# A change to a kernel

A Trainium2 kernel in Tile. Each change is traced through the code before it is run; then its result is given, and at the end why.

## The inputs

From the reference program:

~~~python
D_MODEL = 2048
BATCH = 1
SEQ = 256
DEPTH = 1
DEC_BATCH = 8
DEC_SEQ = 8
PAST_LEN = 2048
PAGE_SIZE = 128
D_MIX = 2 * D_MODEL
GATE_WIDTH = D_MIX // 2
GATE_HEADS = 16
GATE_HEAD_DIM = GATE_WIDTH // GATE_HEADS
CHUNK = 128
SSM_WIDTH = D_MIX - GATE_WIDTH
SSM_HEAD_DIM = 64
SSM_HEADS = SSM_WIDTH // SSM_HEAD_DIM
SSM_GROUPS = 4
SSM_STATE = 128
SSM_CONV = 4
SSM_CHUNK = 128
SSM_CONV_DIM = SSM_WIDTH + 2 * SSM_GROUPS * SSM_STATE
IN_DIM = 2 * GATE_WIDTH + SSM_WIDTH + SSM_CONV_DIM + SSM_HEADS
D_FF = 11 * D_MODEL // 4
FFN_CONV = 3
EPS = 1e-6
kernel_name = "hybrid_chunkmlp_ssd_convffn_step"
_drawn_inputs = setup_inputs
def setup_inputs(seed: int = 0) -> dict:
    key = jax.random.key(seed)
    ks = jax.random.split(key, 32)
    nrm = jax.random.normal
    f32 = jnp.float32
    dt0 = jnp.exp(jax.random.uniform(ks[12], (DEPTH, SSM_HEADS), f32, np.log(1e-3), np.log(1e-1)))
    return {
        "x_prompt": nrm(ks[0], (BATCH, SEQ, D_MODEL), f32),
        "x_sample": nrm(ks[1], (DEC_BATCH, DEC_SEQ, D_MODEL), f32),
        "state_ssm": 0.1 * nrm(ks[2], (DEPTH, DEC_BATCH, SSM_HEADS, SSM_HEAD_DIM, SSM_STATE), f32),
        "state_ssm_conv": nrm(ks[3], (DEPTH, DEC_BATCH, SSM_CONV - 1, SSM_CONV_DIM), f32),
        "state_ffn_conv": nrm(ks[4], (DEPTH, DEC_BATCH, FFN_CONV - 1, 2 * D_FF), f32),
        "norm_mix_pre": 1.0 + 0.1 * nrm(ks[5], (DEPTH, D_MODEL), f32),
        "w_in": nrm(ks[6], (DEPTH, D_MODEL, IN_DIM), f32) * D_MODEL ** -0.5,
        "gate_ln_g": 1.0 + 0.1 * nrm(ks[7], (DEPTH, GATE_WIDTH), f32),
        "gate_ln_b": 0.01 * nrm(ks[8], (DEPTH, GATE_WIDTH), f32),
        "gate_w_s": nrm(ks[9], (DEPTH, GATE_HEADS, CHUNK, CHUNK), f32) * CHUNK ** -0.5,
        "gate_b_s": 1.0 + 0.1 * nrm(ks[10], (DEPTH, GATE_HEADS, CHUNK), f32),
        "ssm_conv_w": nrm(ks[11], (DEPTH, SSM_CONV, SSM_CONV_DIM), f32) * SSM_CONV ** -0.5,
        "ssm_conv_b": 0.01 * nrm(ks[13], (DEPTH, SSM_CONV_DIM), f32),
        "ssm_dt_bias": dt0 + jnp.log(-jnp.expm1(-dt0)),
        "ssm_a_log": jnp.log(jax.random.uniform(ks[14], (DEPTH, SSM_HEADS), f32, 1.0, 16.0)),
        "ssm_d": 1.0 + 0.1 * nrm(ks[15], (DEPTH, SSM_HEADS), f32),
        "ssm_norm_w": 1.0 + 0.1 * nrm(ks[16], (DEPTH, SSM_WIDTH), f32),
        "w_out": nrm(ks[17], (DEPTH, D_MIX, D_MODEL), f32) * D_MIX ** -0.5,
        "norm_mix_post": 1.0 + 0.1 * nrm(ks[18], (DEPTH, D_MODEL), f32),
        "norm_ffn_pre": 1.0 + 0.1 * nrm(ks[19], (DEPTH, D_MODEL), f32),
        "ffn_w_up": nrm(ks[20], (DEPTH, D_MODEL, 2 * D_FF), f32) * D_MODEL ** -0.5,
        "ffn_conv_w": nrm(ks[21], (DEPTH, FFN_CONV, 2 * D_FF), f32) * FFN_CONV ** -0.5,
        "ffn_conv_b": 0.01 * nrm(ks[22], (DEPTH, 2 * D_FF), f32),
        "ffn_w_down": nrm(ks[23], (DEPTH, D_FF, D_MODEL), f32) * D_FF ** -0.5,
        "norm_ffn_post": 1.0 + 0.1 * nrm(ks[24], (DEPTH, D_MODEL), f32),
    }
def setup_inputs(seed=0):
    import zlib
    import numpy as np
    out = dict(_drawn_inputs(seed))
    spreads = {}
    factors = {'gate_ln_b': 5.747, 'ssm_conv_b': 3.861, 'ffn_conv_b': 6.964}
    for name, (base, spread) in spreads.items():
        noise = np.random.default_rng([zlib.crc32(name.encode()), seed]).standard_normal(out[name].shape)
        drawn = base * np.exp(spread * noise) if base else spread * noise
        out[name] = __import__('jax').numpy.asarray(drawn.astype(out[name].dtype))
    for name, factor in factors.items():
        out[name] = (out[name] * factor).astype(out[name].dtype)
    return out
~~~

## The kernel

This version passes the check below. Parts that the changes do not touch are left out, as marked.

~~~python
from contextlib import ExitStack, contextmanager, nullcontext
import concourse.bass as bass
import concourse.tile as tile
from concourse import mybir
from concourse._compat import with_exitstack
from concourse.masks import make_block_diagonal, make_identity, make_lower_triangular, make_upper_triangular
F32 = mybir.dt.float32
F32R = mybir.dt.float32r
I32 = mybir.dt.int32
AF = mybir.ActivationFunctionType
ALU = mybir.AluOpType
PSUM = bass.MemoryType.PSUM
DRAM = bass.MemoryType.DRAM
P = 128
NP = 256
NB, TS = 8, 8
NS = NB * TS
NT = NP + NS
D = 2048
KD = D // P
DFF = 5632
NF = DFF // P
NH = 32
EPS = 1e-6
EARLY = 10
D_COL = 4 * KD + 120 + 8 * NF
# ... lines 27 to 36 left out
):
    nc = tc.nc
    act, dve, pool, pe, sp = nc.scalar, nc.vector, nc.gpsimd, nc.tensor, nc.sync
    w_in, w_out, ffn_w_up, ffn_w_down = w_in[0], w_out[0], ffn_w_up[0], ffn_w_down[0]
    cp = ctx.enter_context(tc.tile_pool(name="cp", bufs=1))
    dr = ctx.enter_context(tc.tile_pool(name="dr", bufs=1, space=DRAM))
    wp = ctx.enter_context(tc.tile_pool(name="wp", bufs=3))
    tp = ctx.enter_context(tc.tile_pool(name="tp", bufs=2))
    mm = ctx.enter_context(tc.tile_pool(name="mm", bufs=4, space=PSUM))
    ms = ctx.enter_context(tc.tile_pool(name="ms", bufs=4, space=PSUM))
    def misc(name):
        return ms.tile([P, 512], F32, tag="ms", name=name)
    ident = cp.tile([P, P], F32, name="ident")
    with tc.high_priority(offset=200000):
        make_identity(nc, ident)
    ones = cp.tile([P, P], F32, name="ones")
    with tc.high_priority(offset=300000):
        dve.memset(ones, 1.0)
        ps = misc("early")
        for _ in range(EARLY):
            pe.matmul(ps[:, :P], ones, ones, start=True, stop=True)
    upper = cp.tile([P, P], F32, name="upper")
    later = cp.tile([P, P], F32, name="later")
    bd2 = cp.tile([P, P], F32, name="bd2")
    bsel = cp.tile([P, 4], F32, name="bsel")
    upper_s = cp.tile([P, NS], F32, name="upper_s")
    cmask = cp.tile([P, NB, 32], F32, name="cmask")
# ... lines 64 to 80 left out
    prm = cp.tile([P, cols.shape[1]], F32, name="prm")
    def col(i):
        return prm[:, i:i + 1]
    def first():
        return tc.high_priority(offset=200000)
    slab_load, split_after, both, rounded = [], [None], [], []
    def slab(src, half=0, begins=False):
        n = src.shape[2]
        with tc.high_priority(offset=100000):
            m = n * src.shape[1]
            if not half:
                both[:] = [wp.tile([P, 1024], F32 if i == 0 else F32R, tag=t, name=t, bufs=3) for i, t in enumerate(("wraw", "whi", "wlo"))]
# ... lines 93 to 101 left out
        def block(k, c, width=P):
            o = k * n + c * width
            return hi[:, o:o + width], lo[:, o:o + width]
        return block
    def by_tokens(ps, x, xs, w, halves, first, last, by_part=False):
        chunks = [(x[i][:, P * c:P * c + P], wi, ps[c][g], g) for c in range(2) for g in halves for i, wi in ((0, 0), (1, 0), (0, 1))]
        both_parts = [(xs, 0, ps[2][g], g) for g in halves]
        high = [(xs[:, :NS], 1, ps[2][g][:NS], g) for g in halves]
        if by_part:
            todo = [p for i in range(2) for p in chunks[i::3]] + both_parts + chunks[2::3] + high
        else:
            todo = chunks + [p for pair in (zip(high, both_parts) if last else zip(both_parts, high)) for p in pair]
        for at, (xi, wi, out, g) in enumerate(todo):
            begins, ends = (out.shape[0] == P and not any(p[2] is out for p in ps_) for ps_ in (todo[:at], todo[at + 1:]))
            made = pe.matmul(out, xi, w[g][wi], start=first and begins, stop=last and ends)
        part_last[:] = [made.ins]
    def banks(name):
        return [[pool_.tile([P, 512], F32, tag=tag, name=name) for _ in range(2)] for pool_, tag in ((mm, "mm"), (mm, "mm"), (ms, "ms"))]
    def accumulate(ps, w, xhi, xlo, first, last):
        whi, wlo = w
        made_so_far[0] += 3
        pe.matmul(ps, whi, xhi, start=first, stop=False)
        pe.matmul(ps, whi, xlo, start=False, stop=False)
        last_made[0] = pe.matmul(ps, wlo, xhi, start=False, stop=last).ins
        return last_made[0]
    def rows_of(w, k0, nk, c0, n):
        return w[k0 * P:(k0 + nk) * P, c0:c0 + n].rearrange("(k p) n -> p k n", p=P)
    hT, part_last = [None, None], []
    bg, side, due, made_so_far, last_made = [], [], {}, [0], [None]
    def advance(tasks, task):
        try:
            need = next(task) or (0, 0)
            due[task] = made_so_far[0] + need[0], need[1]
            return True
        except StopIteration:
            tasks.remove(task)
            return False
    def tick(room=10000):
        def may(task):
            at, least = due.get(task, (0, 0))
            return made_so_far[0] >= at and room >= least
        for task in list(side):
            if may(task):
                advance(side, task)
        while bg and may(bg[0]):
            if advance(bg, bg[0]):
                return
    def finish(task):
        while task in side:
            advance(side, task)
        while task in bg:
            advance(bg, bg[0])
    def project(w, c0, evac, width=512, spare=False, late=None, quiet=0, ready=None, after=None, ahead=1, rate=1, more=None, held=None):
        nb = width // P
        ps = [misc(f"ps_{c0}_{j}") if spare else mm.tile([P, 512], F32, tag="mm", name=f"ps_{c0}_{j}") for j in range(nb)]
# ... lines 157 to 204 left out
    def parts_of(nb):
        return (slice(0, P), slice(P, NT)) if nb == KD - 1 else (slice(0, NT),)
    def chunk_out(w, ck, hi, lo, begins, done=None, rate=1, apart=False):
        for nb in range(KD):
            if nb % 2 == 0:
                wb = slab(rows_of(w, 4 * ck, 4, P * nb, 256))
            ps = mm.tile([P, 512], F32, tag="mm", name=f"pd_{ck}_{nb}")
            for k in range(4):
                made = accumulate(ps[:, :NT], wb(k, nb % 2), hi[:, k, :], lo[:, k, :], k == 0, k == 3)
            with first():
                if begins:
                    act.copy(acc[:, nb, :], ps[:, :NT])
                else:
                    for ts in parts_of(nb) if apart else (slice(0, NT),):
                        added_last[:] = [dve.tensor_tensor(out=acc[:, nb, ts], in0=acc[:, nb, ts], in1=ps[:, ts], op=ALU.add).ins]
            if done is not None:
                done(nb)
            if nb % 2 == 1:
                for _ in range(rate):
                    tick()
        pd_last.append(made)
    def rsqrt_of(ss, scale, n, rows=P, tiles=None):
        v, r, t = tiles or (tp.tile([P, n], F32, tag=f"rs_{i}{n}", name=f"rs_{i}", bufs=b)[:rows] for i, b in (("v", 2), ("r", 3), ("t", 2)))
        dve.tensor_scalar(out=v, in0=ss, scalar1=scale, scalar2=EPS, op0=ALU.mult, op1=ALU.add)
        dve.tensor_scalar(out=r.bitcast(I32), in0=v.bitcast(I32), scalar1=-0.5, scalar2=float(0x5F3759DF),
                          op0=ALU.mult, op1=ALU.add)
        for _ in range(3):
            dve.scalar_tensor_tensor(out=t, in0=v, scalar=-0.5, in1=r, op0=ALU.mult, op1=ALU.mult)
            dve.tensor_tensor(out=t, in0=t, in1=r, op=ALU.mult)
            ins = dve.scalar_tensor_tensor(out=r, in0=t, scalar=1.5, in1=r, op0=ALU.add, op1=ALU.mult).ins
        rsqrt_ins.append(ins)
        return r
    rsqrt_ins, sums_ins, spread_ins, rooted, low, high = [], [], [], [], [], []
    def rsqrt_by_root(rest, ps, scale, rows=P):
        v = tp.tile([P, 3], F32, tag="rs_v3", name="rs_v")[:rows]
        r = tp.tile([P, 3], F32, tag="rs_r3", name="rs_r", bufs=3)[:rows]
        t = tp.tile([P, 3], F32, tag="rs_t3", name="rs_t")[:rows]
        s = tp.tile([P, 3], F32, tag="rs_s3", name="rs_s")[:rows]
# ... lines 243 to 251 left out
    def token_sums(*sqs):
        ps = misc("tsum")
        for c, o in enumerate((0, P, NT - P)):
            for i, sq in enumerate(sqs):
                ins = pe.matmul(ps[:, c:c + 1], sq[:, o:o + P], ones[:, 0:1], start=i == 0, stop=i == len(sqs) - 1).ins
        sums_ins.append(ins)
        return ps[:, 0:3]
    def spread(r, out=None):
        ps = misc("spread")
        for c, o in ((2, NT - P), (0, 0), (1, P)):
            spread_ins.append(pe.transpose(ps[:, o:o + P], r[:, c:c + 1].to_broadcast([P, P]), ident).ins)
        if out is not None:
            act.copy(out, ps[:, :NT])
        return ps[:, :NT]
    SN = NT // 32
    def partial_sums(total, to):
        turned = tp.tile([P, NT], F32, tag="pv", name="turned", bufs=4)
        dve.transpose(out=turned, in_=total)
        small = tp.tile([P, NT], F32, tag="pv", name="small", bufs=4)
        part = small[:, 0:SN]
        dve.tensor_reduce(out=part, in_=turned.rearrange("p (s f) -> p s f", f=32), axis=mybir.AxisListType.X, op=ALU.add)
        sp.dma_start(to, part)
        return small
    def root_by_vector(small, parts, scale, out):
        total, v, r, t = (small[:, SN * i:SN * i + SN] for i in range(1, 5))
        four = small[:, 5 * SN:9 * SN].rearrange("p (i s) -> p i s", i=4)
        for q in range(4):
            sp.dma_start(four[32 * q:32 * q + 32], parts.rearrange("(i t) s -> t i s", i=4))
        dve.tensor_reduce(out=total, in_=four.rearrange("p i s -> p s i"), axis=mybir.AxisListType.X, op=ALU.add)
        rsqrt_of(total, scale, SN, tiles=(v, r, t))
        dve.transpose(out=out.rearrange("p (s f) -> p s f", f=32), in_=r.unsqueeze(2).to_broadcast([P, SN, 32]))
    def add_square(total, x, begins, adder=pool, place=("sq", 2)):
        if begins:
            act.activation(total, x, AF.Square)
        else:
            sq = tp.tile([P, NT], F32, tag=place[0], name="sq", bufs=place[1])
            act.activation(sq, x, AF.Square)
            adder.tensor_tensor(out=total, in0=total, in1=sq, op=ALU.add)
    def squares_of(total):
        one, held = [], []
        def step(nb):
            if nb < KD - 3:
                add_square(total, acc[:, nb, :], nb == 0)
                if nb == 0:
                    act.activation(tp.tile([P, 1], F32, name="root_there", bufs=1), total[:, 0:1], AF.Sqrt)
                return
            with first():
                if nb < KD - 1:
                    held.append(misc("sq_ps")[:, :NT])
                else:
                    one.append(tp.tile([P, NT], F32, tag="sq", name="sq", bufs=2))
# ... lines 303 to 307 left out
    dacs_d = dr.tile([NH, NT + NS], F32, name="dacs_d")
    tot_d = dr.tile([NH, NB], F32, name="tot_d")
    s1_d, x1_d = ([dr.tile([P, 512], F32, name=f"{n}_d{g}") for g in range(3)] for n in ("s1", "x1"))
    b_d = dr.tile([NT, 512], F32, name="b_d")
    ssq_d = [dr.tile([P, NT // 32], F32, name=f"ssq_d{i}") for i in range(4)]
    hp = ctx.enter_context(tc.tile_pool(name="hp", bufs=1))
    hT[0] = hp.tile([P, KD, NT], F32R, tag="h_hi", name="h_hi")
    hT[1] = hp.tile([P, KD, NT], F32R, tag="h_lo", name="h_lo")
    r1 = hp.tile([P, NT], F32, name="r1")
    acc = hp.tile([P, KD, NT], F32, name="acc_mix")
    d_col = prm[:, D_COL:D_COL + 16]
    bias_bc = cp.tile([P, NH], F32, name="bias_bc")
    a_bc = cp.tile([P, NH], F32, name="a_bc")
    prm_at = dict(zip(("norm", "sc", "fw0", "fw1", "fw2", "fb"),
                      ((0, KD, 2 * KD, 3 * KD), (4 * KD, 4 * KD + 96), *((4 * KD + 120 + 2 * NF * i,) for i in range(4)))))
    sst = cp.tile([P, 24, NB, 3], F32, name="sst")
    behind_r1, func_ins = [], []
    def params():
        with tc.issue_after(slab_load[-1]):
            sp.dma_start(prm, cols)
            sp.dma_start(sst, sconv)
    def with_r1_there():
        there = tp.tile([P, 1], F32, name="r1_there")
        behind_r1.append(pool.tensor_copy(there, r1[:, 0:1]).ins)
    def scaled(ps, func, out):
        ev = tp.tile([P, NT], F32, tag="pv", name="ev", bufs=4)
        with first():
            dve.tensor_tensor(out=ev, in0=ps[:, :NT], in1=r1, op=ALU.mult)
        func_ins.append(act.activation(out, ev, func).ins)
    def split(hi, lo, x, scale=None):
        if scale is None:
            act.copy(hi, x)
            made = dve.tensor_tensor(out=lo, in0=x, in1=hi.bitcast(F32), op=ALU.subtract)
        else:
            high.append(act.activation(hi, x, AF.Copy, scale=scale).ins)
            made = dve.scalar_tensor_tensor(out=lo, in0=x, scalar=scale, in1=hi.bitcast(F32), op0=ALU.mult, op1=ALU.subtract)
        return made.ins
    def out_parts(pool_, name):
        return (pool_.tile([P, 4, NT], F32R, tag=f"{name}hi", name=f"{name}hi"),
                pool_.tile([P, 4, NT], F32R, tag=f"{name}lo", name=f"{name}lo"))
    TOK = ((0, P), (P, P), (NP, NS))
    def by_token(ps, x, c):
        pe.transpose(ps, x[:, P * c:P * c + P], ident)
    def to_tokens(x, rows):
        for o in range(0, NT, NS):
            t = tp.tile([P, NT], F32, tag="pv", name="turned", bufs=4)[:, :4 * NS].rearrange("p (r f) -> p r f", r=2)
            dve.transpose(out=t.rearrange("p r (j f) -> p r j f", j=4), in_=x[:, :, o:o + NS].rearrange("p j (r t) -> p r j t", t=32))
            for i in range(4):
                pool.dma_start(rows[o:o + NS, P * i:P * i + P].rearrange("(r t) f -> t r f", t=32), t[32 * i:32 * i + 32])
            yield
    def in_order(ap):
        return ap.rearrange("p (i j f) -> p j i f", j=4, f=32)
    def fourfold(out, x, i):
        act.copy(out.rearrange("p k (q t) -> p k q t", q=4), x[:, :, NP + 32 * i:NP + 32 * i + 32].unsqueeze(2).to_broadcast([P, 4, 4, 32]))
        return out
    with ExitStack() as mctx:
        op = mctx.enter_context(tc.tile_pool(name="op", bufs=1))
        bT = op.tile([P, 4, NT], F32, name="bT")
        cT = op.tile([P, 4, NT], F32, name="cT")
        pts = op.tile([P, 24, 3], F32, name="pts")
        LP = 347
        def conv_proj(c0, k0, out, *room):
            def evac(j, ps):
# ... lines 371 to 373 left out
                else:
                    pad = op.tile([P, LP], F32, tag="pad", name="pad", bufs=3)
# ... lines 376 to 383 left out
                t = op.tile([P, LP], F32, tag="cv", name="cv", bufs=2)
# ... lines 385 to 396 left out
        def heads_in(g, *room):
            xs = op.tile([P, 4, NT], F32, tag="xs", name="xs", bufs=2)
            conv_proj(X0 + 512 * g, 4 * g, lambda j: xs[:, j, :], *room)
            return xs
        dt = op.tile([P, 5, NH], F32, name="dt")
        sums = op.tile([P, 3, NH], F32, name="sums")
        dec = op.tile([P, 5, NH], F32, name="dec")
        ed = op.tile([P, 4, 4], F32, name="ed")
        tote = op.tile([P, NH, NB], F32, name="tote")
        ps_dt = []
        def dt_columns(s):
            with tc.high_priority(offset=100000):
                raw = wp.tile([P, 1024], F32, tag="wraw", name="wraw_dt", bufs=3)
                sp.dma_start(raw.rearrange("p (k n) -> p k n", n=P), rows_of(w_in, 8 * s, 8, DT0 - 96, P))
            dve.tensor_tensor(out=w_dt[:, 8 * s:8 * s + 8], in0=raw.rearrange("p (k n) -> p k n", n=P)[:, :, 96:],
                              in1=pre[:, 8 * s:8 * s + 8].unsqueeze(2).to_broadcast([P, 8, NH]), op=ALU.mult)
        def dt_products():
            ps_dt.append(misc("ps_dt"))
            for kt in range(KD):
                q = slice(32 * (kt % 4), 32 * (kt % 4) + 32)
                pe.matmul(ps_dt[0][q, :NT], w_dt[:, kt], xf[:, kt, :], start=kt < 4, stop=kt >= KD - 4, tile_position=(0, q.start))
        def steps():
            dtf = op.tile([P, NT + NS + 2 * P], F32, tag="dtf", name="dtf", bufs=1)
# ... lines 420 to 431 left out
            e = op.tile([P, 5, NH], F32, name="sp_e")
            q = dec
            z2 = tp.tile([P, NT], F32, tag="pv", name="sp_z2", bufs=4)[:, :5 * NH].rearrange("p (c h) -> p c h", c=5)
# ... lines 435 to 452 left out
            sums_of = op.tile([P, NT + NS + 2 * P], F32, tag="dtf", name="sums_of", bufs=1)
# ... lines 454 to 481 left out
            totc = op.tile([NH, NB], F32, name="totc")
# ... lines 483 to 497 left out
        with tc.tile_pool(name="gp", bufs=1) as gp:
            vt = gp.tile([P, 3, D], F32, name="vt")
# ... lines 500 to 503 left out
            wS = gp.tile([P, 4, NB, TS], F32, name="wS")
            pool.memset(wS[NS:], 0.0)
            held = gp.tile([P, 1], F32, name="held")
            def load_x(k, n):
                cs = slice(KD + NT * k if k else 0, KD + NT * (k + n))
                act.dma_start(flat[:, cs], xT[:, cs])
# ... lines 510 to 515 left out
            def x_ready(k0, nk):
                with tc.high_priority(offset=100000), tc.issue_after(rounded[0]) if rounded else nullcontext():
                    for kt in range(k0, k0 + nk):
                        x = xf[:, kt, :]
                        x_split.append(act.activation(hT[0][:, kt, :], x, AF.Copy, scale=pre[:, kt:kt + 1]).ins)
                        dve.scalar_tensor_tensor(out=hT[1][:, kt, :], in0=x, scalar=pre[:, kt:kt + 1],
                                                 in1=hT[0][:, kt, :].bitcast(F32), op0=ALU.mult, op1=ALU.subtract)
                        if kt % 2 == 0 and kt < 10:
                            with tc.issue_after(x_split[-1]):
                                load_x(kt + 6, 2)
                        for i in range(2):
                            dve.tensor_copy(xs_two[kt // 8][:, kt % 8, NS * i:NS * i + NS], hT[i][:, kt, NP:])
            def x_squares(kt):
                sq = acc[:, kt:kt + 2, :]
                act.activation(sq, xf[:, kt:kt + 2, :], AF.Square)
                if kt:
                    dve.tensor_tensor(out=acc[:, 0:2, :], in0=acc[:, 0:2, :], in1=sq, op=ALU.add)
            def root():
                dve.tensor_tensor(out=acc[:, 0, :], in0=acc[:, 0, :], in1=acc[:, 1, :], op=ALU.add)
                ps = misc("tsum")
                for c in range(2):
                    pe.matmul(ps[:, c:c + 1], acc[:, 0, P * c:P * c + P], ones[:, 0:1], start=True, stop=True)
                for h in range(2):
                    pe.matmul(ps[64 * h:64 * h + 64, 2:3], acc[:, 0, NP:NT], ones[:, 0:1], start=True, stop=True, tile_position=(0, 64 * h))
                return rsqrt_of(ps[:, 0:3], 1.0 / D, 3)
            w_dt = op.tile([P, 4, NT], F32, tag="xs", name="w_dt", bufs=2).rearrange("p j n -> p (j n)")[:, :KD * NH]\
                .rearrange("p (k n) -> p k n", n=NH)
            xs_two = [gp.tile([P, 4, NT], F32R, tag="vf", name="xs_two", bufs=2).rearrange("p j n -> p (j n)")[:, :8 * P]
                      .rearrange("p (k n) -> p k n", n=P) for _ in range(2)]
            for n in range(2):
# ... lines 546 to 585 left out
                with first():
                    for c, g in ((0, 0), (0, 1), (1, 0), (1, 1), (2, 0), (2, 1)):
                        at, src = slice(0, NS if c == 2 else P), ps[c][g]
                        if c == 2:
                            src = acc[:, 2 + 2 * g:4 + 2 * g, :].rearrange("p k n -> p (k n)")[:NS, :512]
# ... lines 591 to 596 left out
            def layer_norm():
                mv = gp.tile([P, 3, 2], F32, name="mv")
                pool.memset(mv, 1.0)
                for c, (o, n) in enumerate(TOK):
                    st = gp.tile([P, 4, 6], F32, tag="bn", name="bn", bufs=2)
                    for q in range(4):
                        dve.bn_stats(st[:n, q, :], vt[:n, c, 512 * q:512 * q + 512])
                    dve.bn_aggr(mv[:n, c, :], st[:n].rearrange("p a b -> p (a b)"))
                    yield
                lr = rsqrt_of(mv[:, :, 1], 1.0, 3)
                rows = []
                def load(q):
                    cs = slice(512 * q, 512 * q + 512)
                    for name, src in (("lg", gate_ln_g), ("lb", gate_ln_b)):
                        rows.append(gp.tile([P, 512], F32, tag=name, name=name, bufs=2))
                        with tc.issue_after(behind_r1[0]):
                            pool.dma_start(rows[-1], src[0:1, cs].broadcast_to([P, 512]))
                load(0)
                load(1)
                yield
                for q in range(4):
                    for c, (o, n) in enumerate(TOK):
                        v = vt[:n, c, 512 * q:512 * q + 512]
                        dve.scalar_tensor_tensor(out=v, in0=v, scalar=mv[:n, c, 0:1], in1=rows[2 * q][:n], op0=ALU.subtract, op1=ALU.mult)
                        dve.scalar_tensor_tensor(out=v, in0=v, scalar=lr[:n, c:c + 1], in1=rows[2 * q + 1][:n], op0=ALU.mult, op1=ALU.add)
                        if c == 2 and q < 2:
                            load(q + 2)
                        yield
                act.dma_start(o_v_p[0, 0].rearrange("t h d -> t (h d)"), vt[:, 1, :])
                act.dma_start(o_v_s[0].rearrange("b t h d -> (b t) (h d)"), vt[:NS, 2, :])
            def gate_up(g):
                uf = gp.tile([P, 4, NT], F32, tag="vf", name="uf", bufs=2)
                project(w_in, U0 + 512 * g, lambda j, ps: scaled(ps, AF.Gelu, uf[:, j, :]))
                return uf
            def gate_mix(g, uf, res):
                wT = gp.tile([P, 4, P], F32, tag="wT", name="wT", bufs=1)
                w8 = gp.tile([NS, 4, TS], F32, tag="w8", name="w8", bufs=1)
                bs = gp.tile([P, 4, P], F32, tag="bs", name="bs", bufs=1)
                with tc.issue_after(behind_r1[0]):
                    pool.dma_start(wT, gate_wT[:, 4 * g:4 * g + 4, :])
                    pool.dma_start(w8, gate_w8[:, 4 * g:4 * g + 4, :])
                    pool.dma_start(bs, gate_b_s[0:1, 4 * g:4 * g + 4, :].broadcast_to([P, 4, P]))
                yield
                with tc.issue_after(rsqrt_ins[1]):
                    dve.tensor_tensor(out=wT, in0=wT, in1=upper.unsqueeze(1).to_broadcast([P, 4, P]), op=ALU.mult)
                    for j in range(4):
                        dve.tensor_tensor(out=wS[:NS, j], in0=w8[:, j].unsqueeze(1).to_broadcast([NS, NB, TS]),
                                          in1=upper_s[:NS].rearrange("p (b t) -> p b t", b=NB), op=ALU.mult)
                yield
                hi, lo = out_parts(hp, "o")
                res += hi, lo
                for j in range(4):
                    fs = slice(512 * g + P * j, 512 * g + P * j + P)
                    ps = misc("sg")
                    for c in range(2):
                        pe.matmul(ps[:, P * c:P * c + P], vt[:, c, fs], wT[:, j, :], start=True, stop=True)
                    pe.matmul(ps[:, NP:NT], vt[:, 2, fs], wS[:, j].rearrange("p b t -> p (b t)"), start=True, stop=True)
                    s = tp.tile([P, NT], F32, tag="ev", name="s", bufs=2)
                    dve.tensor_tensor(out=s[:, :NP].rearrange("p (c t) -> p c t", c=2),
                                      in0=ps[:, :NP].rearrange("p (c t) -> p c t", c=2),
                                      in1=bs[:, j, :].unsqueeze(1).to_broadcast([P, 2, P]), op=ALU.add)
                    dve.tensor_tensor(out=s[:, NP:].rearrange("p (b t) -> p b t", b=NB),
                                      in0=ps[:, NP:NT].rearrange("p (b t) -> p b t", b=NB),
                                      in1=bs[:, j, :TS].unsqueeze(1).to_broadcast([P, NB, TS]), op=ALU.add)
                    dve.tensor_tensor(out=s, in0=s, in1=uf[:, j, :], op=ALU.mult)
                    split(hi[:, j, :], lo[:, j, :], s)
                    if j % 2:
                        yield
            normed = layer_norm()
            bg.append(normed)
            rooms = [gp.tile([P, 4, NT], F32, tag="vf", name="room", bufs=2) for _ in range(2)]
            conv_proj(B0, 16, lambda j: bT[:, j, :], rooms[0])
            conv_proj(C0, 20, lambda j: cT[:, j, :], rooms[1])
            bg.append(tasks)
            b_turned = to_tokens(bT, b_d)
            bg.append(b_turned)
            b_raw = op.tile([P, 4, NT], F32, tag="xs", name="b_raw", bufs=2).rearrange("p j n -> p (j n)")
# ... lines 674 to 676 left out
            finish(b_turned)
            for c in range(2):
                pool.dma_start(b_raw[:, 512 * c:512 * c + 512], b_d[P * c:P * c + P])
            for g in range(4):
                res = []
                mix = gate_mix(g, uf, res)
                bg.append(mix)
                if g < 3:
                    uf = gate_up(g + 1)
                    finish(mix)
                    chunk_out(w_out, g, *res, g == 0)
            finish(mix)
            hi, lo = res
        with tc.tile_pool(name="sd", bufs=1) as sd:
            btok = sd.tile([P, 2, 512], F32, name="btok")
            bsp = sd.tile([P, 2, 512], F32R, name="bsp")
            shared = op.tile([P, NT + NS + 2 * P], F32, tag="dtf", name="cb_cms", bufs=1)
            cb, cms = shared[:, :NT + NS], shared[:, NT + NS:].rearrange("p (b i) -> p b i", b=NB)
            pool.tensor_copy(cb[:NS, :NS], ident[:NS, :NS])
            pool.tensor_copy(cb[NS:, NT:], ident[NS:, NS:])
            for c in range(2):
                act.copy(btok[:, c].rearrange("p (j i f) -> p j i f", j=4, f=32), in_order(b_raw[:, 512 * c:512 * c + 512]))
            b4 = [sd.tile([P, 512], F32, tag=tag, name="b4", bufs=n) for tag, n in (("s1", 1), ("xde", 2))]
            for i in range(2):
                o = NP + 32 * i
                sp.dma_start(b4[i], b_d[o:o + 32].unsqueeze(0).broadcast_to([4, 32, 512]))
            def b_of_samples():
                for i in range(2):
                    act.copy(bsp[:, i].rearrange("p (j i f) -> p j i f", j=4, f=32), in_order(b4[i]))
                    for rs in (slice(32, 64), slice(96, P)):
                        h = bsp[rs, i].rearrange("p (j i f) -> p j i f", j=4, f=32)
                        dve.tensor_tensor(out=h, in0=in_order(b4[i][rs]), in1=h.bitcast(F32), op=ALU.subtract)
            def load_state(g, i):
                st = [sd.tile([P, 512], F32, tag="st", name="st", bufs=6) for _ in range(2)]
                for h in range(2):
                    sp.dma_start(st[h], state_ssm[4 * h + i, g])
                return st
            sts_of = {g: [] for g in range(4)}
            def by_head(ap):
                return ap.rearrange("p (h d) -> p h d", d=64)
            x_of = {0: x0}
            rest, y_made = [], {}
            def ssd(g):
                xs = x_of[g]
                h0 = 8 * g
                bs = slice(P * g, P * g + P)
                def load_sums(j):
                    cs = sd.tile([P, 2, NT], F32, tag="cs", name="cs", bufs=3)
                    o = NS * (j // 2)
                    sp.dma_start(cs, dacs_d[h0 + 2 * j:h0 + 2 * j + 2, o:o + NT].unsqueeze(0).broadcast_to([P, 2, NT]))
                    return cs
                sts = sts_of[g]
                if g == 0:
                    sts += [load_state(0, i) for i in range(3)]
                st3 = [sd.tile([P, 2, NT], F32, tag="cs", name="st3", bufs=3).rearrange("p i n -> p (i n)")[:, :512] for _ in range(2)]
                for h in range(2):
                    sp.dma_start(st3[h], state_ssm[4 * h + 3, g])
                cs_of = {0: load_sums(0)}
                x4 = sd.tile([P, 2, 512], F32, tag="xsp", name="x4", bufs=1)
                for i in range(2):
                    fourfold(x4[:, i].rearrange("p (k n) -> p k n", n=P), xs, i)
                xdt = sd.tile([P, 3, 512], F32, tag="xdt", name="xdt", bufs=1)
                def times(out, ps, c, at=slice(0, P), h=slice(0, 8)):
                    n = h.stop - h.start
                    dve.tensor_tensor(out=by_head(out), in0=by_head(ps),
                                      in1=dt[at, c, h0 + h.start:h0 + h.stop].unsqueeze(2).to_broadcast([at.stop - at.start, n, 64]), op=ALU.mult)
                def decayed(i, c):
                    xde = sd.tile([P, 512], F32, tag="xde", name="xde", bufs=2)
                    pool.tensor_tensor(out=by_head(xde), in0=by_head(xdt[:, c, :]),
                                       in1=dec[:, i, h0:h0 + 8].unsqueeze(2).to_broadcast([P, 8, 64]), op=ALU.mult)
                    return xde
                def x_of_samples(i):
                    ps = misc("xt_ps")
                    for j in range(4):
                        by_token(ps[:, P * j:P * j + P], x4[:, i, P * j:P * j + P], 0)
                    return ps
                def samples_split(i, ps):
                    xq = sd.tile([P, 512], F32, tag="xde", name="xq", bufs=2)
                    times(xq, ps, 3 + i)
                    act.copy(xsp[:, i], xq)
                    dve.tensor_tensor(out=xsp[64:, i], in0=xq[64:], in1=xsp[64:, i].bitcast(F32), op=ALU.subtract)
                def samples_rows(i, ps):
                    for r in range(2):
                        at = slice(64 - 64 * r + 32 * i, 96 - 64 * r + 32 * i)
                        times(xdt[at, 2, 256 * r:256 * r + 256], ps[at, 256 * r:256 * r + 256], 2, at, slice(4 * r, 4 * r + 4))
                for c in range(2):
                    ps = misc("xt_ps")
# ... lines 764 to 775 left out
                dve.tensor_tensor(out=cb[:, NS:NT].rearrange("p (c t) -> p c t", c=2),
                                  in0=ps[:, :NP].rearrange("p (c t) -> p c t", c=2),
                                  in1=upper.unsqueeze(1).to_broadcast([P, 2, P]), op=ALU.mult)
                dve.tensor_tensor(out=cb[NS:, :NS], in0=ps[NS:, NP:NT], in1=upper_s[NS:], op=ALU.mult)
                dve.tensor_tensor(out=cb[:NS, NT:], in0=ps[:NS, NP:NT], in1=upper_s[:NS], op=ALU.mult)
                for hb in range(2):
                    dve.tensor_tensor(out=cms[:, 4 * hb:4 * hb + 4], in0=cmask[:, 4 * hb:4 * hb + 4],
                                      in1=cT[:, g, NP + 32 * hb:NP + 32 * hb + 32].unsqueeze(1).to_broadcast([P, 4, 32]),
                                      op=ALU.mult)
                if g == 0:
                    yield 48, 0
                    with tc.issue_after(last_made[0]):
                        b_of_samples()
                yield 48, 72
                ps_x = [x_of_samples(i) for i in range(2)]
                ps_s = misc("s1_ps")
                pe.matmul(ps_s, btok[:, 0, bs], x0d, start=True, stop=True)
                ps_yo = misc("yo_ps")
                def with_c(i, st):
                    for r in range(2):
                        for h in range(2):
                            row = 64 * r + 32 * h
                            pe.matmul(ps_yo[row:row + 32, :256], cms[:, 4 * h + i, :], st[h][:, 256 * r:256 * r + 256],
                                      start=i == 0, stop=i == 3, tile_position=(0, row))
                def picked(i):
                    bm = sd.tile([P, 2, P], F32R, tag="bm", name="bm", bufs=2)
                    act.activation(bm, bsp[:, :, bs].bitcast(F32), AF.Copy, scale=bsel[:, i:i + 1])
                    return bm
                def shrunk(i, st):
                    with first():
                        for h in range(2):
                            pool.tensor_tensor(out=by_head(st[h]), in0=by_head(st[h]),
                                               in1=tote[:, h0:h0 + 8, 4 * h + i:4 * h + i + 1].to_broadcast([P, 8, 64]), op=ALU.mult)
                def grown(st, bm):
                    for h in range(2):
                        ps = misc("up_ps")
                        made = pe.matmul(ps, bm[:, h], xsp[:, h], start=True, stop=True)
                        with first():
                            dve.tensor_tensor(out=st[h], in0=st[h], in1=ps, op=ALU.add)
                    return made.ins
                def store_state(i, st, by=act):
                    for h in range(2):
                        by.dma_start(o_ssm_s[4 * h + i, g], st[h])
                def yo_to_xdt():
                    for r in range(2):
                        at = slice(64 * r, 64 * r + 64)
                        dve.tensor_tensor(out=by_head(xdt[at, 2, 256 * r:256 * r + 256]), in0=by_head(ps_yo[at, :256]),
                                          in1=ed[at, g, :].unsqueeze(2).to_broadcast([64, 4, 64]), op=ALU.mult)
                bms = {}
                def end(i, by=act):
                    made = grown(sts[i], bms.pop(i))
                    store_state(i, sts[i], by)
                    return made
                for i in range(4):
                    with_c(i, sts[i] if i < 3 else st3)
                xsp = sd.tile([P, 2, 512], F32R, tag="xsp", name="xsp", bufs=1)
                s1 = sd.tile([P, 512], F32, tag="s1", name="s1", bufs=1)
                samples_split(0, ps_x[0])
                act.copy(s1, ps_s)
                yield 24, 0
                made = {}
                def places(hl):
                    return ((NS, P), (NS + P, P), (0, NS)) if hl < 4 else ((0, P), (P, P), (NP, NS))
                def decays(hl):
                    j, i = hl // 2, hl % 2
                    at = places(hl)
                    if i == 0:
                        cs = cs_of[j]
                        cpx = sd.tile([P, 2, P], F32, tag="cpx", name="cpx", bufs=2)
                        act.activation(cpx, cs[:, :, at[1][0]:at[1][0] + P], AF.Exp)
                        pool.tensor_tensor(out=cpx, in0=cpx, in1=cT[:, g, P:2 * P].unsqueeze(1).to_broadcast([P, 2, P]),
                                           op=ALU.mult)
                    else:
                        cs, cpx = made[hl - 1][1:]
                    m = cs[:, i]
                    for c, (o, n) in enumerate(at):
                        act.activation(m[:, o:o + n], m[:, o:o + n], AF.Relu, scale=-1.0, bias=sums[:, c, h0 + hl:h0 + hl + 1])
                    act.activation(m, m, AF.Exp, scale=-1.0)
                    o = NS * (hl // 4)
                    dve.tensor_tensor(out=m, in0=m, in1=cb[:, o:o + NT], op=ALU.mult)
                    made[hl] = m, cs, cpx
                def products(j):
                    ps = misc("y_ps")
                    pair = [(i, *made[2 * j + i]) for i in range(2)]
                    def both(cols, w, x, **flags):
                        for i, m, _, cpx in pair:
                            hl = 2 * j + i
                            pe.matmul(ps[64 * i:64 * i + 64, cols], w(hl), x(hl, m, cpx), tile_position=(0, 64 * i), **flags)
                    def hs(hl):
                        return slice(64 * hl, 64 * hl + 64)
                    c0, c1, sm = (slice(o, o + n) for o, n in places(2 * j))
                    both(slice(0, P), lambda hl: xdt[:, 0, hs(hl)], lambda hl, m, cpx: m[:, c0], start=True, stop=True)
                    both(slice(P, NP), lambda hl: xdt[:, 1, hs(hl)], lambda hl, m, cpx: m[:, c1], start=True, stop=False)
                    both(slice(P, NP), lambda hl: s1[:, hs(hl)], lambda hl, m, cpx: cpx[:, hl % 2, :], start=False, stop=True)
                    both(slice(NP, NT), lambda hl: xdt[:, 2, hs(hl)], lambda hl, m, cpx: m[:, sm], start=True, stop=True)
                    y_made[g] = j
                    y = xs[:, j, :]
# ... lines 873 to 881 left out
                for n in range(13 - e):
                    if n == 0:
                        samples_split(1, ps_x[1])
                    if n == 1:
                        for i in range(2):
                            samples_rows(i, ps_x[i])
                        yo_to_xdt()
                    if n in ends and not (n == 10 and g == 3):
                        end(ends[n])
                    for i in picks.get(n, ()):
# ... lines 892 to 895 left out
                    with tc.issue_after(last_made[0]):
                        for j in decays_of.get(n, ()):
                            cs_of[j] = load_sums(j)
                        if n in states and states[n][0] < 4:
                            sts_of[states[n][0]].append(load_state(*states[n]))
                    if n in shrinks:
                        shrunk(shrinks[n], sts[shrinks[n]])
                    if n in heads:
                        with tc.issue_after(last_made[0]):
                            decays(heads[n])
                    if n < 12 - e:
                        yield 24, 48 if n + 1 in (0, 1, 2, 5, 7, 10) and (g < 3 or n < 7) else 0
                x1d = decayed(1, 1)
                pool.tensor_tensor(out=by_head(s1), in0=by_head(s1),
                                   in1=dec[:, 2, h0:h0 + 8].unsqueeze(2).to_broadcast([P, 8, 64]), op=ALU.mult)
                if g == 3:
                    at_end[g] = s1, x1d
                    rest.append(lambda: end(3, pool))
                else:
                    yield 24, 24
                    sp.dma_start(s1_d[g], s1)
                    sp.dma_start(x1_d[g], x1d)
            at_end = {}
            def load_ends():
                s1s = sd.tile([P, 3, 512], F32, tag="xdt", name="s1s", bufs=1)
                for g in range(3):
                    x1 = sd.tile([P, 2, NT], F32, tag="cs", name="x1s", bufs=3).rearrange("p i n -> p (i n)")[:, :512]
                    sp.dma_start(x1, x1_d[g])
                    sp.dma_start(s1s[:, g], s1_d[g])
                    at_end[g] = s1s[:, g], x1
            def final(g):
                ps = misc("fin_ps")
                s1, x1d = at_end[g]
                yield pe.matmul(ps, btok[:, 1, P * g:P * g + P], x1d, start=True, stop=True).ins
                act.copy(x1d, ps)
                yield
                dve.tensor_tensor(out=s1, in0=s1, in1=x1d, op=ALU.add)
                pool.dma_start(o_ssm_p[g], s1)
                yield
            tasks = [ssd(g) for g in range(4)]
            res = [[] for _ in range(4)]
            def heads_out(g):
                ssq = hp.tile([P, NT], F32, tag="ssq", name="ssq")
                y = x_of.pop(g)
                def z_evac(j, ps):
                    while y_made.get(g, -1) < j:
                        advance(bg, bg[0])
                    zs = tp.tile([P, NT], F32, tag="ev", name="zs", bufs=2)
                    with first():
                        scaled(ps, AF.Silu, zs)
                        dve.tensor_tensor(out=y[:, j, :], in0=y[:, j, :], in1=zs, op=ALU.mult)
                        add_square(ssq, y[:, j, :], j == 0, dve)
                project(w_in, Z0 + 512 * g, z_evac)
                def norm():
                    yield 24, 0
                    small = partial_sums(ssq, ssq_d[g])
                    yield 24, 0
                    rb = tp.tile([P, NT], F32, tag="pv", name="rb", bufs=4)
                    root_by_vector(small, ssq_d[g], 1.0 / 512, rb)
                    res[g] += [h[:, KD - 4:] for h in hT] if g == 3 else out_parts(hp, "o")
                    for j in range(4):
                        dve.tensor_tensor(out=y[:, j, :], in0=y[:, j, :], in1=rb, op=ALU.mult)
                        split(res[g][0][:, j, :], res[g][1][:, j, :], y[:, j, :], col(prm_at["norm"][3] + 4 * g + j))
                task = norm()
                side.append(task)
                return task
            def heads_in_next(g):
                x_of[g] = heads_in(g)
                bg.append(tasks[g])
# ... lines 965 to 981 left out
            sq2 = hp.tile([P, NT], F32, tag="ssq", name="sq2")
# ... lines 983 to 1009 left out
            sq3 = hp.tile([P, NT], F32, tag="ssq", name="sq3")
            xr, added = {}, []
            def load_x(q):
                xr[q] = op.tile([P, 4, NT], F32, tag="xs", name="xr", bufs=2)
                sp.dma_start(xr[q], xT[:, KD + 4 * q * NT:KD + (4 * q + 4) * NT].rearrange("p (k n) -> p k n", n=NT))
            def x1_ready(k0, nk):
                for kt in range(k0, k0 + nk):
                    q, k = kt // 4, kt % 4
                    a = acc[:, kt, :]
                    with first() if kt < 2 else tc.high_priority(offset=100000):
# ... lines 1020 to 1023 left out
                        if kt < 3:
                            with tc.issue_after(high[-1]):
                                next(ends[kt])
                        if k == 3 and q < 2:
                            load_x(q + 2)
            load_x(0)
# ... lines 1030 to 1035 left out
            room = [op.tile([P, 4, NT], F32, tag="xs", name="sq_two", bufs=2) for _ in range(2)]
# ... lines 1037 to 1045 left out
    with tc.tile_pool(name="fp", bufs=1) as fp:
        r3 = fp.tile([P, NT], F32, name="r3")
        LF = 338
        ptf = fp.tile([P, 2 * NF, 2], F32, name="ptf")
        def ffn_up(g):
            fst = fp.tile([P, 2, 4, NB, 2], F32, tag="fst", name="fst", bufs=2)
# ... lines 1052 to 1054 left out
            stg = fp.tile([P, 2, 4, NB, 2], F32, tag="stg", name="stg", bufs=2)
            gcv = fp.tile([P, 4, LF], F32, tag="gcv", name="gcv", bufs=2)
            hi = fp.tile([P, 4, NT], F32R, tag="fhi", name="fhi", bufs=2)
            lo = fp.tile([P, 4, NT], F32R, tag="flo", name="flo", bufs=2)
            def evac(half, j, ps):
                k = NF * half + 4 * g + j
                n = 336
                pad = fp.tile([P, LF], F32, tag="pad", name="pad", bufs=5)
# ... lines 1063 to 1071 left out
                else:
                    t = fp.tile([P, LF], F32, tag="ucv", name="ucv", bufs=2)
# ... lines 1074 to 1083 left out
                a = fp.tile([P, NT], F32, tag="a", name="a", bufs=2)
# ... lines 1085 to 1089 left out
            if g == 0:
# ... lines 1091 to 1104 left out
                ps = mm.tile([P, 512], F32, tag="mm", name="ps_other")
# ... lines 1106 to 1118 left out
        sq4 = fp.tile([P, NT], F32, name="sq4")
        ident_r = fp.tile([P, P], F32R, name="ident_r")
        act.copy(ident_r, ident)
        squares, one = squares_of(sq4)
        def last(nb):
            a = acc[:, nb, :]
            squares(nb)
            act.activation(a, a, AF.Copy, scale=col(prm_at["norm"][2] + nb))
        IN_PARTS = (0, 1, 2, 4, 5, 7, 8, 9, 11, 12, 13, 14)
        def x1_parts(nb):
            if nb in IN_PARTS:
                split(hT[0][:, (nb - 4) % KD, :], hT[1][:, (nb - 4) % KD, :], x1[:, nb, :])
        NG = NF // 4
        nxt = ffn_up(0)
        for g in range(NG):
# ... lines 1134 to 1136 left out
            if g == 0:
                acc = fp.tile([P, KD, NT], F32, name="acc_ffn")
            chunk_out(ffn_w_down, g, hi, lo, g == 0, last if g == NG - 1 else x1_parts if g == NG - 2 else None, apart=g == NG - 1)
        act.dma_start(o_fconv_p, ptf)
        BY_PE, BY_VECTOR, BY_POOL = (1, 5, 7, 9, 11, 12, 14), (0, 2, 4, 8, 13), (3, 6, 10, 15)
        x1p, taken = {}, {}
        @contextmanager
        def behind(eng):
            with tc.issue_after(taken[eng]) if eng in taken else nullcontext():
                yield
        def hand_over(pool_, tag, *blocks):
            for nb in blocks:
                with behind("pe"):
                    x1p[nb] = pool_.tile([P, 512], F32, tag=tag, name="x1p")[:, :NT]
                    if nb in IN_PARTS:
                        pe.matmul(x1p[nb], ident_r, hT[0][:, (nb - 4) % KD, :], start=True, stop=False)
                        made = pe.matmul(x1p[nb], ident_r, hT[1][:, (nb - 4) % KD, :], start=False, stop=nb in BY_VECTOR)
                    else:
                        made = pe.matmul(x1p[nb], ident, x1[:, nb, :], start=True, stop=nb in BY_VECTOR)
                    taken["pe"] = made.ins
        def add_in(nb):
            with behind("pe"):
                taken["pe"] = pe.matmul(x1p[nb], ident, acc[:, nb, :], start=False, stop=True).ins
            with behind("act"):
                taken["act"] = act.copy(acc[:, nb, :], x1p[nb]).ins
        def by_vector(*ops):
            for op, nb in ops:
                f = acc[:, nb, :]
                with behind("dve"):
                    taken["dve"] = dve.tensor_tensor(out=f, in0=f, in1=r4 if op == ALU.mult else x1p[nb], op=op).ins
# ... lines 1167 to 1175 left out
        with behind("pe"):
            r4 = spread(r)
            r4s = fp.tile([P, NT], F32, name="r4s")
# ... lines 1179 to 1210 left out
_OUTS = [
# ... lines 1212 to 1219 left out
    def blocks(v):
        return v.reshape(-1, P).T
    def states(v, n):
        return v.reshape(v.shape[0], v.shape[1], n, P).transpose(3, 2, 0, 1)
# ... lines 1224 to 1242 left out
def returned(r):
    import numpy as np
    y = r["out_y"].transpose(2, 1, 0).reshape(NT, D)
    def rows(v):
        return np.moveaxis(v, (1, 0), (-2, -1)).reshape(*v.shape[2:], -1)
    def heads(v):
        return v.transpose(0, 1, 3, 2).reshape(1, -1, NH, 64, P)
    out = (y[:NP][None], y[NP:].reshape(NB, TS, D), heads(r["out_ssm_state_prompt"][None]),
           rows(r["out_ssm_conv_prompt"])[None, None], rows(r["out_ffn_conv_prompt"])[None, None],
           r["out_chunk_v_prompt"], heads(r["out_ssm_state_sample"]),
           rows(r["out_ssm_conv_sample"])[None], rows(r["out_ffn_conv_sample"])[None], r["out_chunk_v_sample"])
    return tuple(np.ascontiguousarray(v) for v in out)
def kernel(**inputs):
# ... lines 1256 to 1262 left out
    args = [nc.dram_tensor(name, a.shape, _mybir.dt.from_np(a.dtype), kind="ExternalInput").ap() for name, a in arrays.items()]
    for name, shape in _OUTS:
        args.append(nc.dram_tensor(f"out_{name}", shape, _mybir.dt.float32, kind="ExternalOutput").ap())
# ... lines 1266 to 1270 left out
~~~

## The check

Each version is built for the chip and then run in the instruction-level simulator with its race detector on. The run must end, and the outputs must be finite and agree with the reference within bounds. A version can fail by a data race, a semaphore race, a deadlock, NaN or inf, wrong values, a read of memory that it has not written, or a refusal by the build. The simulator fills memory that was never written with NaN and refuses most reads of bytes that still belong to an earlier tile. Tile gives a tile its slot at its first write; tiles of one tag take their slots in the order in which the code first writes them, while other ready work may be reordered; a deadlock over slots is found when the kernel is built.

## Change 1, to the kernel above

~~~diff
--- before.py
+++ after.py
@@ -677,6 +677,11 @@
             finish(b_turned)
             for c in range(2):
                 pool.dma_start(b_raw[:, 512 * c:512 * c + 512], b_d[P * c:P * c + P])
+            b4 = [[tp.tile([P, NT], F32, tag="pv", name="b4", bufs=4)[:, :256] for _ in range(2)] for _ in range(2)]
+            for i in range(2):
+                o = NP + 32 * i
+                for h in range(2):
+                    pool.dma_start(b4[i][h], b_d[o:o + 32, 256 * h:256 * h + 256].unsqueeze(0).broadcast_to([4, 32, 256]))
             for g in range(4):
                 res = []
                 mix = gate_mix(g, uf, res)
@@ -696,16 +701,14 @@
             pool.tensor_copy(cb[NS:, NT:], ident[NS:, NS:])
             for c in range(2):
                 act.copy(btok[:, c].rearrange("p (j i f) -> p j i f", j=4, f=32), in_order(b_raw[:, 512 * c:512 * c + 512]))
-            b4 = [sd.tile([P, 512], F32, tag=tag, name="b4", bufs=n) for tag, n in (("s1", 1), ("xde", 2))]
-            for i in range(2):
-                o = NP + 32 * i
-                sp.dma_start(b4[i], b_d[o:o + 32].unsqueeze(0).broadcast_to([4, 32, 512]))
             def b_of_samples():
                 for i in range(2):
-                    act.copy(bsp[:, i].rearrange("p (j i f) -> p j i f", j=4, f=32), in_order(b4[i]))
-                    for rs in (slice(32, 64), slice(96, P)):
-                        h = bsp[rs, i].rearrange("p (j i f) -> p j i f", j=4, f=32)
-                        dve.tensor_tensor(out=h, in0=in_order(b4[i][rs]), in1=h.bitcast(F32), op=ALU.subtract)
+                    for h in range(2):
+                        out = bsp[:, i].rearrange("p (j i f) -> p j i f", j=4, f=32)[:, :, 2 * h:2 * h + 2]
+                        raw = in_order(b4[i][h])
+                        act.copy(out, raw)
+                        for rs in (slice(32, 64), slice(96, P)):
+                            dve.tensor_tensor(out=out[rs], in0=raw[rs], in1=out[rs].bitcast(F32), op=ALU.subtract)
             def load_state(g, i):
                 st = [sd.tile([P, 512], F32, tag="st", name="st", bufs=6) for _ in range(2)]
                 for h in range(2):
@@ -904,7 +907,7 @@
                         with tc.issue_after(last_made[0]):
                             decays(heads[n])
                     if n < 12 - e:
-                        yield 24, 48 if n + 1 in (0, 1, 2, 5, 7, 10) and (g < 3 or n < 7) else 0
+                        yield 24, 96 if n == 2 else 48 if n + 1 in (0, 1, 2, 5, 7, 10) and (g < 3 or n < 7) else 0
                 x1d = decayed(1, 1)
                 pool.tensor_tensor(out=by_head(s1), in0=by_head(s1),
                                    in1=dec[:, 2, h0:h0 + 8].unsqueeze(2).to_broadcast([P, 8, 64]), op=ALU.mult)
@@ -956,6 +959,8 @@
                     for j in range(4):
                         dve.tensor_tensor(out=y[:, j, :], in0=y[:, j, :], in1=rb, op=ALU.mult)
                         split(res[g][0][:, j, :], res[g][1][:, j, :], y[:, j, :], col(prm_at["norm"][3] + 4 * g + j))
+                        if j == 1:
+                            yield 24, 0
                 task = norm()
                 side.append(task)
                 return task
~~~

### Trace

1. The diff, hunk by hunk.
 - Hunk 1, after `finish(b_turned)` and the `b_raw` loads: four tiles `b4[i][h]`, each a `[:, :256]` view of a `[P, NT]` tile of pool `tp`, tag "pv", `bufs=4`. Four `pool.dma_start` calls fill them from `b_d[o:o + 32, 256 * h:...]`.
 - Hunk 2, in the `sd` block: the old `b4` (tags "s1" and "xde" of `sd`) and its two `sp.dma_start` calls go. `b_of_samples` now works per half.
 - Hunk 3, in `ssd`: the yield at n == 2 carries 96 instead of 48 or 0.
 - Hunk 4, in `norm`: a `yield 24, 0` follows j == 1.

2. Shapes of hunks 1 and 2. `b_d` is `[NT, 512]`. For i=0, o=256, for i=1, o=288; rows reach 320 = NT. Columns are 0:256 and 256:512. The source `[32, 256]` becomes `[4, 32, 256]`, 128 rows of 256 floats, and the destination is `[128, 256]`. The bounds hold and the element counts agree, in the same form as the removed 4x32x512 DMA into `[128, 512]`.

3. Do the halves land in the right columns of `bsp`? `in_order` splits 256 columns as (i j f) with j=4, f=32, so i=2 and the view is `[P, 4, 2, 32]`. `out` is `[P, 4, 4, 32]` cut at `2 * h:2 * h + 2`, also `[P, 4, 2, 32]`. Column 128*i + 32*j + f of the full row has i = 0, 1 in half 0 and i = 2, 3 in half 1. The mapping equals the old one. The subtract uses `raw[rs]` and `out[rs]`, both starting at partition 32 or 96, so its two SBUF inputs share a quadrant, as the Trainium skill's page "VectorE: DVE Perf Modes" asks. All four (i, h) pairs cover `bsp`. Values are right if the instructions run.

4. Who writes `b_d` before the new loads? `to_tokens(bT, b_d)` does, with five trips of o = 0, 64, ..., 256, and `finish(b_turned)` has traced them all before hunk 1. The last trip writes rows 256:320. Tile tracks the DRAM tile, so the loads wait for those writes. No race here.

5. Slots of tag "pv". Its users in `tp` are `turned`, `small`, `ev` (in `scaled`), `sp_z2`, `rb`, and now `b4`. Each prints `bufs=4`, so there are four slots of `[P, NT]`, 1280 bytes per partition each. The byte total does not grow. The slot count is what has to be run by hand.

6. First writes in code order around hunk 1. The `turned` tiles of `to_tokens` come before; each is read by its four `pool.dma_start` calls and then freed. `gate_up(0)` sits in left-out lines around 674-676 or later than those; whatever its place, `uf` exists before the loop because `gate_mix(g, uf, res)` takes it. Then `b4[0][0]`, `b4[0][1]`, `b4[1][0]`, `b4[1][1]` are first written by their DMAs. Four tiles of one tag with four slots: once the last is placed, every "pv" slot holds a `b4` tile. These four slots come free only as the readers of `b4` finish.

7. Where are the readers of `b4`? Only in `b_of_samples`: `act.copy(out, raw)` and the subtracts. It is called from `ssd(0)` under `if g == 0: yield 48, 0`, in the `sd` block, which is after the whole `for g in range(4)` gate loop.

8. Does anything between need a "pv" slot? Trip g=0 of the gate loop: `bg.append(mix)`, then `uf = gate_up(1)`. That calls `project(w_in, U0 + 512, lambda j, ps: scaled(ps, AF.Gelu, uf[:, j, :]))`. `scaled` makes `ev = tp.tile([P, NT], F32, tag="pv", name="ev", bufs=4)` and writes it with `dve.tensor_tensor(out=ev, ...)`. A width of 512 gives four such tiles; trips g = 0, 1, 2 give twelve. All follow the four `b4` writes in code order, and trip 3 calls no `gate_up`. `project` has left-out lines, but the evac passed in is printed and must produce `uf`.

9. Could the first `ev` of `gate_up(1)` jump ahead of `b4`? It is under `first()`, an offset of 200000, but tiles of one tag are first written in code order, so the priority does not move it ahead. It needs a slot that a `b4` tile gives up.

10. Could `b_of_samples` run early instead, since other ready work may be reordered? Its output `bsp` is a tile of `sd`, opened after `gp` is closed. The printed lines do not show whether the bytes of `bsp` coincide with a particular `gp` tile. The second edge is firm: `with tc.issue_after(last_made[0]): b_of_samples()`. `issue_after` adds edges only on the engine of its instruction, and `last_made[0]` is a matmul, while `b_of_samples` holds ACT and DVE instructions.

11. Correction to step 10: by that rule the `issue_after` edge binds PE instructions only, so it does not hold the ACT copies either. The remaining question is whether anything else ties the copies behind `gate_up(1)`. `gp` is a pool scope inside `mctx`, and `sd` is entered right after it is left, so `sd` takes the stack space `gp` gave up. `gp` holds `vt` at 3*2048*4 = 24576 bytes from its start, plus `wS` and the "vf" pair of 2*5120 bytes. `sd` starts at the same base: `btok` takes 4096 bytes and `bsp` 4096, which lie inside the first 24576 bytes if both pools lay tiles out from the base in order, that is, within `vt`. `vt` is read by every `gate_mix(g)` up to g=3.

12. Close of the chain on that layout. `bsp` waits for the last reader of `vt`, `gate_mix(3)`: its `pe.matmul(... vt ...)` products for group 3. Those share the PE queue with `project` of `gate_up(1)` and `chunk_out`. The `s` product needs `uf` of `gate_up(3)`, which needs `ev`, which needs a `b4` slot, which needs `b_of_samples` to finish with `bsp`. Even for another address inside `gp`, such as the "vf" tiles holding `uf`, the same `ev` is behind it. The cycle is `ev` -> slot -> `b4` readers -> `bsp` space -> `gp` release -> `gate_mix` -> `uf` -> `ev`.

13. Does the PE side stall too? The four `mm` banks of `gate_up(1)` are emptied only by the `ev` writes. `chunk_out(w_out, 0, ...)` asks for a bank of tag "mm" next and gets none, so no later matmul into "mm" proceeds. Nothing on PE breaks the cycle.

14. Hunk 3. `96 if n == 2` parses as the second tuple element, giving (24, 96). `tick` compares it with `room`, 10000 by default; `finish` and `z_evac` call `advance` directly, so they never starve on it. The room values inside `project` are left out. It changes timing only.

15. Hunk 4. `res[g]` is filled before the j loop, so for g < 3 a `chunk_out` traced between the halves would read unwritten j = 2, 3 columns. `finish(task)` would complete it; the calls are in left-out lines 965-981, so nothing is concluded. `rb` keeps one "pv" slot over the yield and leaves three for `ev`.

16. Weighing. The indexing, the DRAM order and the operands hold. The fault met first is the "pv" tag: four `b4` tiles fill all four slots before the gate loop, their only readers come after it, and the loop's twelve `ev` tiles need those slots. The forecast is a deadlock over slots, found while the kernel is built.

Verdict before the run: it deadlocks (chance of passing: 4 in 100).

### Result

The version deadlocked.

~~~text
DeadlockException: Deadlock detected!
Tile pad_4599 (needed by I-4600, InstMemset from kernel.py::378) is waiting for a slot of tag 'pad' (without tag= or offset=, a tile's tag is its name) of pool 'op' (bufs=3); all of that tag's slots are held by pad_4515, pad_4541, pad_4573.
Tile bs_3609 (needed by I-3612, InstDMACopy from kernel.py::638) is waiting for a slot of tag 'bs' (without tag= or offset=, a tile's tag is its name) of pool 'gp' (bufs=1); all of that tag's slots are held by bs_3027.
Tile ev_2664 (needed by I-2665, InstTensorTensor from kernel.py::335) is waiting for a slot of tag 'pv' of pool 'tp' (bufs=4); all of that tag's slots are held by b4_2400, b4_2401, b4_2402, b4_2403.
Tile pd_0_0_2724 (needed by I-2725, InstMatmult from kernel.py::123) is waiting for a slot of tag 'mm' of pool 'mm' (bufs=4); all of that tag's slots are held by ps_512_0_2409, ps_512_1_2410, ps_512_2_2411, ps_512_3_2412.
Tile whi_2821 (needed by I-2824, InstTensorCopy from kernel.py::100) is waiting for a slot of tag 'whi' (without tag= or offset=, a tile's tag is its name) of pool 'wp' (bufs=3); all of that tag's slots are held by whi_2719, whi_2753, whi_2787.
Tile s_3152 (needed by I-3153, InstTensorTensor from kernel.py::655) is waiting for a slot of tag 'ev' of pool 'tp' (bufs=2); all of that tag's slots are held by s_3102, s_3112.
Tile wT_4154 (needed by I-4157, InstDMACopy from kernel.py::636) is waiting for a slot of tag 'wT' (without tag= or offset=, a tile's tag is its name) of pool 'gp' (bufs=1); all of that tag's slots are held by wT_3607.
Tile wraw_2922 (needed by I-2925, InstDMACopy from kernel.py::94) is waiting for a slot of tag 'wraw' (without tag= or offset=, a tile's tag is its name) of pool 'wp' (bufs=3); all of that tag's slots are held by wraw_2820, wraw_2854, wraw_2888.
[cut]
~~~

## Trying a fix

Steps 6 to 8 found it: `b4_2400` to `b4_2403` hold all four "pv" slots, `ev_2664` waits, and `pd_0_0_2724` behind `ps_512_0_2409` follows as step 13 says. The loads must follow `gate_up(3)`, so they move past the gate loop. The message is cut.

~~~diff
--- before.py
+++ after.py
@@ -678,9 +678,4 @@
             for c in range(2):
                 pool.dma_start(b_raw[:, 512 * c:512 * c + 512], b_d[P * c:P * c + P])
-            b4 = [[tp.tile([P, NT], F32, tag="pv", name="b4", bufs=4)[:, :256] for _ in range(2)] for _ in range(2)]
-            for i in range(2):
-                o = NP + 32 * i
-                for h in range(2):
-                    pool.dma_start(b4[i][h], b_d[o:o + 32, 256 * h:256 * h + 256].unsqueeze(0).broadcast_to([4, 32, 256]))
             for g in range(4):
                 res = []
@@ -691,4 +686,9 @@
                     finish(mix)
                     chunk_out(w_out, g, *res, g == 0)
+            b4 = [[tp.tile([P, NT], F32, tag="pv", name="b4", bufs=4)[:, :256] for _ in range(2)] for _ in range(2)]
+            for i in range(2):
+                o = NP + 32 * i
+                for h in range(2):
+                    pool.dma_start(b4[i][h], b_d[o:o + 32, 256 * h:256 * h + 256].unsqueeze(0).broadcast_to([4, 32, 256]))
             finish(mix)
             hi, lo = res
~~~

All `ev` tiles of the gate loop now come before `b4`, and `gate_mix(3)` uses no "pv" tile, so `gp` can be released for `bsp`. The `ev` tiles of `heads_out(0)` wait in `z_evac` for `y_made`, which is set after `b_of_samples` is traced. No space is added. The risk is a "pv" tile in a left-out line before `b_of_samples`, or an unfinished `norm` after its new yield. Both look less likely than a pass. Chance of passing: 80 in 100.

The patched version passed the check.

The run confirms that no deadlock is left in the check with the loads behind `gate_up(3)`; the patched version was not run on a chip. The patch cures the fault and gives up the overlap of the loads with most of the gate loop. "The loads must follow `gate_up(3)`" is too strong: a tag apart from "pv" could hold `b4` before the loop, if space allows. The yields of 96 and after j == 1 were not tested alone.

## Why change 1 failed

The deciding rule comes from the statement of the check: tiles of one tag are first written in code order, each into a free slot. A tile that comes later in that order cannot pass the earlier ones, whatever its priority. Before the change `b4` used the tags "s1" and "xde" of `sd`, and its tiles were first written after the gate loop, so in that loop the "pv" slots went round among tiles with readers close behind. That `bsp` waits for space still used by `gp` is likely, and the message does not name that pair.

On a chip. The build stops while the instructions are being ordered, so no program exists and nothing reaches a chip.

The trace in hindsight. The forecast was right, and steps 6 to 8 decided it. Step 13 holds too, by the banks that the message lists.

Step 1 says that the yield at n == 2 carried "48 or 0" before; n + 1 is 3, which is not in the list, so it carried 0. Step 10 calls the `issue_after` edge "firm", which is false, as step 11 itself corrects. Steps 11 and 12 rest on a guessed layout of `sd` over `gp`, hedged there. Step 14 says that hunk 3 "changes timing only", which is too narrow: `tick` compares the value with `room` to choose when the task is advanced, so it can also change the order in which the code writes instructions, and with it the order of first writes within a tag. Step 15 left the `res[g]` doubt open on left-out lines; the patched version keeps that hunk, so the check did not fail on it.

To carry over. When a load is moved earlier into tiles of a shared tag, count how many of that tag's `bufs` the loaded tiles hold until their last readers, and see whether the slots left are enough for the tiles first written in between, which may take turns in them. If they are not, ask whether those readers can run before those writes.
